# A change to a kernel

A Trainium2 kernel in Tile for eight cores. Each change is traced through the code before it is run; then its result is given, and at the end why.

## The inputs

From the reference program:

~~~python
D_MODEL = 1024
BATCH = 1
SEQ = 2048
DEPTH = 1
PLE_DIM = 256
EXPAND = 2
D_MIX = EXPAND * D_MODEL
GLA_WIDTH = D_MIX // 2
GLA_HEADS = 4
GLA_KEY_WIDTH = GLA_WIDTH // 2
GLA_HEAD_K = GLA_KEY_WIDTH // GLA_HEADS
GLA_HEAD_V = GLA_WIDTH // GLA_HEADS
GLA_GATE_RANK = 16
GLA_GATE_NORMALIZER = 16.0
GLA_CHUNK = 64
SSD_WIDTH = D_MIX - GLA_WIDTH
SSD_HEAD_DIM = 64
SSD_HEADS = SSD_WIDTH // SSD_HEAD_DIM
SSD_GROUPS = 2
SSD_HEADS_PER_GROUP = SSD_HEADS // SSD_GROUPS
SSD_STATE = 128
SSD_CONV = 4
SSD_CHUNK = 64
SSD_CONV_DIM = SSD_WIDTH + 2 * SSD_GROUPS * SSD_STATE
EPS = 1e-6
SPLIT_SIZES = (GLA_KEY_WIDTH, GLA_KEY_WIDTH, GLA_WIDTH, GLA_WIDTH, GLA_GATE_RANK, SSD_WIDTH, SSD_CONV_DIM, SSD_HEADS)
D_IN_PROJ = sum(SPLIT_SIZES)
kernel_name = 'hymba_gla_ssd_hybrid_block'
_first_inputs = setup_float32
_narrow_inputs = setup_float32
~~~

The reference program's inputs, by name, type and shape, before any split over the cores:

~~~text
x: bfloat16 [1, 2048, 1024]
p: bfloat16 [1, 1, 2048, 256]
norm_w: bfloat16 [1, 1024]
w_in: bfloat16 [1, 1024, 5664]
gla_gate_up: bfloat16 [1, 16, 512]
gla_gate_b: bfloat16 [1, 512]
gla_norm_w: bfloat16 [1, 256]
conv_w: bfloat16 [1, 4, 1536]
conv_b: bfloat16 [1, 1536]
dt_bias: bfloat16 [1, 16]
a_log: bfloat16 [1, 16]
d_skip: bfloat16 [1, 16]
ssd_norm_w: bfloat16 [1, 1024]
w_out: bfloat16 [1, 2048, 1024]
w_pe: bfloat16 [1, 256, 1024]
w_pe_gate: bfloat16 [1, 1024, 1024]
pe_norm_w: bfloat16 [1, 1024]
final_norm_w: bfloat16 [1024]
~~~

## The kernel

This version passes the check below. Parts that the changes do not touch are left out, as marked.

~~~python
import numpy as np
import ml_dtypes
import concourse.bass as bass
from concourse import mybir
from concourse.libnrt import PhysicalAddress, get_dma_mask_from_physical, logical_to_physical_core_id
from concourse.kernels.custom_comms.operand import DstId, remote_transfer
BF = mybir.dt.bfloat16
F32 = mybir.dt.float32
AF = mybir.ActivationFunctionType
OP = mybir.AluOpType
AX = ("core_a", "core_b", "hbm")
EPS = 1e-6
ALL = [list(range(8))]
def input_shard_spec():
    return {"p": (None, None, AX, None)}
def _consts():
    t = np.arange(128)
    ident = np.eye(128)
    m1 = (t[:, None] > t[None, :]).astype(np.float32)
    m2 = (t[:, None] <= t[None, :]).astype(np.float32)
    lo = (t <= 63).astype(np.float32)
    m2c = m2 - lo[:, None]
    ones = np.ones((128, 128))
    ext = np.stack([np.ones(128), lo], 1)
    return np.concatenate([ident, m1, m2, m2c, ones, ext], 1).astype(ml_dtypes.bfloat16)
# ... lines 26 to 34 left out
def _plan0(parity):
    phys = [logical_to_physical_core_id(lg, parity, trn_type="TRN2") for lg in range(128)]
    out = {}
    for lg, ps in enumerate(phys):
        pd = phys[lg - lg % 8]
        out[ps] = (lg % 8, pd, get_dma_mask_from_physical(ps, pd))
    return out
def kernel(tc, ins, outs):
    nc = tc.nc
    V, S, G, T, SY = nc.vector, nc.scalar, nc.gpsimd, nc.tensor, nc.sync
    out = outs[0]
    cst_d = nc.inline_tensor(_consts(), name="cst_tab")
    msk_d = nc.inline_tensor(_masks(), name="msk_tab")
    plans = [_plan0(0), _plan0(1)]
    from contextlib import ExitStack
    with ExitStack() as es:
        cp = es.enter_context(tc.sbuf_pool(name="cp", bufs=1))
        wp = es.enter_context(tc.sbuf_pool(name="wp", bufs=1))
        tp = es.enter_context(tc.sbuf_pool(name="tp", bufs=8))
        tq = es.enter_context(tc.sbuf_pool(name="tq", bufs=2))
        dp = es.enter_context(tc.sbuf_pool(name="dp", bufs=12))
        pj = es.enter_context(tc.psum_pool(name="pj", bufs=4))
        pw = es.enter_context(tc.psum_pool(name="pw", bufs=2))
# ... lines 58 to 64 stand in the diff
        x = cp.tile([128, 2, 1024], BF, name="x")
        misc = cp.tile([33, 1024], BF, name="misc")
        xh = misc[0:3, :]
        for c in range(2):
            SY.dma_start(out=x[:, c, :], in_=ins["x"][0, bass.ds(pid * 256 + c * 128, 128), :])
        nhalf = cp.tile([128, 4], F32, name="nhalf")
        G.memset(nhalf[:], -0.5)
        rown = cp.tile([8, 128], BF, name="rown")
        rowc = cp.tile([60, 128], BF, name="rowc")
        rowm = cp.tile([16, 128], BF, name="rowm")
        vec = lambda n: ins[n][0].rearrange("(b p) -> b p", p=128)
        S.dma_start(out=rown[:], in_=vec("norm_w"))
        gup = cp.tile([17, 512], BF, name="gup")
        S.dma_start(out=gup[0:16, :], in_=ins["gla_gate_up"][0])
        S.dma_start(out=gup[16:17, :], in_=ins["gla_gate_b"][0:1, :])
        warm = cp.tile([128, 4], F32, name="warm")
        S.activation(warm[:], nhalf[:], AF.Exp)
        dtb = cp.tile([128, 16], BF, name="dtb")
        alg = cp.tile([128, 16], BF, name="alg")
        G.dma_start(out=dtb[:], in_=ins["dt_bias"][0:1, :].partition_broadcast(128))
        G.dma_start(out=alg[:], in_=ins["a_log"][0:1, :].partition_broadcast(128))
        G.dma_start(out=rowc[0:48, :], in_=ins["conv_w"][0].rearrange("j (b p) -> (j b) p", p=128))
        G.dma_start(out=rowc[48:60, :], in_=vec("conv_b"))
        w_sm = cp.tile([128, 8, 32], BF, name="w_sm")
        win = ins["w_in"][0].rearrange("(k p) n -> p k n", p=128)
        SY.dma_start(out=w_sm[:, :, 0:16], in_=win[:, :, 3072:3088])
        SY.dma_start(out=w_sm[:, :, 16:32], in_=win[:, :, 5648:5664])
        msk = cp.tile([128, 64], F32, name="msk")
        SY.dma_start(out=xh, in_=ins["x"][0, bass.ds(((pid + 7) % 8) * 256 + 253, 3), :])
        SY.dma_start(out=msk[:], in_=msk_d[bass.ds(pid, 1), :].partition_broadcast(128))
        def wload(src, name, slot):
# ... lines 96 to 106 stand in the diff
        SY.dma_start(out=dsk[:], in_=ins["d_skip"][0:1, :].partition_broadcast(128))
        SY.dma_start(out=rowm[0:8, :], in_=vec("pe_norm_w"))
        SY.dma_start(out=rowm[8:16, :], in_=vec("ssd_norm_w"))
        gwr = cp.tile([128, 256], BF, name="gwr")
        SY.dma_start(out=gwr[:], in_=ins["gla_norm_w"][0:1, :].partition_broadcast(128))
        pin = cp.tile([128, 2, 256], BF, name="pin")
# ... lines 113 to 119 stand in the diff
            V.tensor_scalar(ss[0:n, 0:w], ss[0:n, 0:w], 1.0 / width, EPS, op0=OP.mult, op1=OP.add)
            G.tensor_tensor(rs[0:n, :], ss[0:n, 0:w], nhalf[0:n, 0:w], op=OP.pow)
            return rs
        def sumsq(srcs, n, tag):
            ss = tq.tile([128, 4], F32, name="ss" + tag, tag="ss", bufs=4)
            for i, s_ in enumerate(srcs):
                junk = tp.tile([128, 1024], BF, name="junk", tag="jk", bufs=2)
                S.activation(junk[0:n, 0:s_.shape[-1]], s_, AF.Square, accum_out=ss[0:n, i:i + 1])
            return ss
        coln = cp.tile([128, 8], F32, name="coln")
        colc = cp.tile([128, 60], BF, name="colc")
        colb = cp.tile([128, 12], F32, name="colb")
        colm = cp.tile([128, 16], F32, name="colm")
        nw, pnw, sw = coln[:], colm[:, 0:8], colm[:, 8:16]
        def columns(rows, n, *dsts):
            pc = pst([128, 1024], BF)
            T.transpose(pc[:, 0:n], rows[:], ident[0:n, 0:n])
            for d, lo, hi in dsts:
                V.tensor_copy(d[:], pc[:, lo:hi])
        order = tc.manual_schedule(engines={mybir.EngineType.Activation, mybir.EngineType.DVE, mybir.EngineType.Pool})
        order.__enter__()
        rss = []
# ... lines 142 to 157 stand in the diff
        gl = cp.tile([17, 256], BF, name="gl")
        G.memset(gl[:], 1.0)
        ps = pst([128, 512])
        for k in range(8):
            T.matmul(ps[0:16, 0:256], w_sm[:, k, 0:16], own(k), start=(k == 0), stop=(k == 7))
        V.tensor_copy(gl[0:16, :], ps[0:16, 0:256])
        ps = pst([128, 2, 16])
        for c in range(2):
            for k in range(8):
                T.matmul(ps[:, c, :], tok(k, c), w_sm[:, k, 16:32], start=(k == 0), stop=(k == 7))
# ... lines 168 to 180 stand in the diff
        V.tensor_tensor(uT[:, :, 1:4], ps[:, :, 0:3], nw.unsqueeze(2).to_broadcast([128, 8, 3]), op=OP.mult)
        S.activation(warm[:], nhalf[:], AF.Softplus)
        for c in range(2):
            ps = pst([128, 512])
            T.matmul(ps[:], gl[:, c * 128:(c + 1) * 128], gup[:], start=True, stop=True)
            S.activation(la[:, c, :], ps[:], AF.Softplus, scale=-1.0)
            if c == 0:
                S.activation(dt[:], dv[:], AF.Softplus)
                V.scalar_tensor_tensor(abf[:], dt[:], -1.0, an[:].unsqueeze(1).to_broadcast([128, 2, 16]),
                                       op0=OP.mult, op1=OP.mult)
        S.activation(warm[:], nhalf[:], AF.Exp)
        order.__exit__(None, None, None)
        ee = cp.tile([128, 2, 4, 256], BF, name="ee", tag="ee")
        eq, ek = ee[:, 0], ee[:, 1]
        gx = cp.tile([128, 2, 4, 2], F32, name="gx")
        psx = pst([128, 2, 4, 2])
        for c in range(2):
            for h in range(4):
                T.matmul(psx[:, c, h, :], la[:, c, h * 128:(h + 1) * 128], ext, start=True, stop=True)
        V.tensor_scalar(gx[:], psx[:], -1.0 / 16, None, op0=OP.mult)
        ld = cp.tile([128, 12], F32, name="ld")
        V.tensor_tensor(ld[:, 0:4], gx[:, 0, :, 0], gx[:, 1, :, 0], op=OP.add)
        psd = pst([128, 112])
# ... lines 204 to 208 left out
        ldg = cp.tile([128, 8, 12], F32, name="ldg")
        with tc.collective(replica_groups=ALL, shared_outs=[ldg[:]], sems=1) as cc:
            inc = cc.remote_dma_broadcast_einops(ldg[:], ld[:], remote_sem=cc.sems[0],
                                                 repeat="R p f -> S p R f")
            cc.wait_inc(cc.sems[0], inc, acquire=[ldg[:]])
        for c in range(2):
            ps = pst([128, 4, 128])
            for h in range(4):
                T.matmul(ps[:, h, :], la[:, c, h * 128:(h + 1) * 128], m2c, start=True, stop=True)
            S.activation(ek[:, :, c * 128:(c + 1) * 128], ps[:], AF.Exp, scale=0.0625)
            S.activation(eq[:, :, c * 128:(c + 1) * 128], ps[:], AF.Exp, scale=-0.0625)
        T.matmul(psd[:, 0:16], m1, abf[:, 0, :], start=True, stop=True)
        T.matmul(psd[:, 16:32], m1, abf[:, 0, :], start=True, stop=False)
        T.matmul(psd[:, 16:32], ones, abf[:, 1, :], start=False, stop=True)
        T.matmul(psd[:, 32:48], m1, abf[:, 1, :], start=True, stop=True)
        T.matmul(psd[:, 48:64], m2, abf[:, 0, :], start=True, stop=True)
        T.matmul(psd[:, 64:80], m2, abf[:, 1, :], start=True, stop=True)
        T.matmul(psd[:, 80:96], ones, abf[:, 0, :], start=True, stop=True)
        g_lm = cp.tile([128, 2, 4], F32, name="g_lm")
        g_el = cp.tile([128, 2, 4], F32, name="g_el")
        g_em = cp.tile([128, 2, 4], F32, name="g_em")
        g_c1 = cp.tile([128, 4], F32, name="g_c1")
        V.tensor_tensor(g_lm[:], gx[:, :, :, 0], gx[:, :, :, 1], op=OP.subtract)
# ... lines 232 to 237 stand in the diff
        ecum = lambda c: wd[:, 3 + c, :]
# ... lines 239 to 244 stand in the diff
            for i in range(2):
                h = hp * 2 + i
                for k in range(8):
                    T.matmul(ps[:, i, :], wk[:, k, h * 128:(h + 1) * 128], own(k), start=(k == 0), stop=(k == 7))
            V.tensor_tensor(kd[:, hp * 2:hp * 2 + 2, :], ps[:], ek[:, hp * 2:hp * 2 + 2, :], op=OP.mult)
        columns(rowc, 60, (colc, 0, 60), (colb, 48, 60))
        id4 = ident.unsqueeze(1).to_broadcast([128, 4, 128])
        dgs = []
        for b in range(12):
            dg = dp.tile([128, 4, 128], BF, name=f"dg{b}", tag="dg")
            dgs.append(dg)
# ... lines 256 to 277 stand in the diff
                ra = tp.tile([128, 8, 128], BF, name="ra", tag="t2")
                (G if g else V).tensor_tensor(ra[:], abf[:, c, g * 8:(g + 1) * 8].unsqueeze(2).to_broadcast([128, 8, 128]),
                                m2.unsqueeze(1).to_broadcast([128, 8, 128]), op=OP.mult)
                raf = ra[:].rearrange("p h i -> p (h i)")
                ps = pw.tile([128, 1024], F32, name="psw", tag="pw")
# ... lines 283 to 288 stand in the diff
            ps = pst([128, 512])
            for j in range(4):
                T.matmul(ps[:, 0:256], dgc(b, j), xb[:, b, 1 + j:257 + j], start=(j == 0), stop=(j == 3))
            S.activation(bct[:, b - 8, :], ps[:, 0:256], AF.Silu, bias=cbias(b))
        for c in range(2):
            for hf in range(2):
                ps = pst([128, 512])
                T.matmul(ps[:], ones[32:33, :], cbr[:, hf * 512:(hf + 1) * 512], start=True, stop=False)
                for bb in range(4):
                    b = hf * 4 + bb
                    for j in range(4):
                        T.matmul(ps[:, bb * 128:(bb + 1) * 128], xb[:, b, 1 + j + c * 128:129 + j + c * 128],
                                 dgc(b, j), start=False, stop=(bb == 3 and j == 3))
                S.activation(xs[:, c, hf * 512:(hf + 1) * 512], ps[:], AF.Silu)
        btok = cp.tile([128, 2, 2, 128], BF, name="btok")
        ps = pst([128, 2, 2, 128], BF)
        for c in range(2):
            for g in range(2):
# ... lines 307 to 314 stand in the diff
                S.copy(v[:, c, hf * 512:(hf + 1) * 512], ps[:])
        st = cp.tile([128, 2048], BF, name="st", tag="TT")
        xr = lambda c: xs[:, c, :].rearrange("p (h q) -> p h q", h=16)
        bc16 = lambda a: a.unsqueeze(2).to_broadcast([128, 16, 64])
        xe = cp.tile([128, 3, 1024], BF, name="xe", tag="R")
        for i, c in ((1, 0), (2, 1), (0, 0)):
            V.tensor_tensor(xe[:, i, :].rearrange("p (h q) -> p h q", h=16), xr(c), bc16(wd[:, i, :]), op=OP.mult)
        for g in range(2):
            ps = pst([128, 4, 128])
            for tt in range(4):
                t = g * 4 + tt
# ... lines 326 to 368 stand in the diff
            for i in range(2):
                h = hp * 2 + i
                for k in range(8):
                    T.matmul(ps[:, i, :], wq[:, k, h * 128:(h + 1) * 128], own(k), start=(k == 0), stop=(k == 7))
            V.scalar_tensor_tensor(qd[:, hp * 2:hp * 2 + 2, :], ps[:], 128.0 ** -0.5, eq[:, hp * 2:hp * 2 + 2, :],
                                   op0=OP.mult, op1=OP.mult)
        djs = {}
        dj2 = cp.tile([128, 7, 4, 128], BF, name="dj2", tag="Q")
        for q in range(3):
            for j in range(7):
                dj = dj2[:, j] if q == 2 else dp.tile([128, 4, 128], BF, name=f"dj{q}{j}", tag="dg")[:]
                djs[j, q] = dj
                (G if j % 3 == 2 else V).tensor_tensor(
                    dj, id4, cob[:, j, q * 4:q * 4 + 4].unsqueeze(2).to_broadcast([128, 4, 128]), op=OP.mult)
        djt = lambda j, t: djs[j, t // 4][:, t % 4, :]
        sc = cp.tile([128, 2, 4, 128], BF, name="sc")
        G.memset(sc[64:128, :, :, 0:64], 0.0)
        for c in range(2):
            ps = pst([128, 4, 128])
            for h in range(4):
                T.matmul(ps[:, h, 64:128], kd[:, h, c * 128:(c + 1) * 128], qd[:, h, c * 128 + 64:(c + 1) * 128],
                         start=True, stop=True)
                T.matmul(ps[0:64, h, 0:64], kd[:, h, c * 128:c * 128 + 64], qd[:, h, c * 128:c * 128 + 64],
                         start=True, stop=True)
            V.tensor_tensor(sc[:, c, :, 64:128], ps[:, :, 64:128],
                            m2[:, 64:128].unsqueeze(1).to_broadcast([128, 4, 64]), op=OP.mult)
            V.tensor_tensor(sc[0:64, c, :, 0:64], ps[0:64, :, 0:64],
                            m2[0:64, 0:64].unsqueeze(1).to_broadcast([64, 4, 64]), op=OP.mult)
        cbm = cp.tile([128, 2, 2, 128], BF, name="cbm")
        ps = pst([128, 2, 2, 128])
        for c in range(2):
            for g in range(2):
                T.matmul(ps[:, c, g, :], bct[:, g, c * 128:(c + 1) * 128], bct[:, 2 + g, c * 128:(c + 1) * 128],
                         start=True, stop=True)
        V.tensor_tensor(cbm[:].rearrange("p c g i -> p (c g) i"), ps[:].rearrange("p c g i -> p (c g) i"),
                        m2.unsqueeze(1).to_broadcast([128, 4, 128]), op=OP.mult)
        for c in range(2):
            for g in range(2):
                V.tensor_tensor(W[:, c, g], W[:, c, g], cbm[:, c, g, :].unsqueeze(1).to_broadcast([128, 8, 128]),
                                op=OP.mult)
        xdt = cp.tile([128, 2, 1024], BF, name="xdt")
        xsd = xs
        for c in range(2):
            V.tensor_tensor(xdt[:, c, :].rearrange("p (h q) -> p h q", h=16), xr(c), bc16(dt[:, c, :]), op=OP.mult)
# ... lines 413 to 435 stand in the diff
        for h in range(4):
            for j in range(7):
                T.matmul(ps[:, h * 256:(h + 1) * 256], djt(j, h), stg[:, j, h * 256:(h + 1) * 256],
                         start=(j == 0), stop=(j == 6))
        for h in range(4):
            hs = slice(h * 256, (h + 1) * 256)
            S.activation(sig[:, 0, hs], ps[:, hs], AF.Copy, scale=g_em[:, 0, h:h + 1])
        for h in range(4):
            hs = slice(h * 256, (h + 1) * 256)
            V.scalar_tensor_tensor(sig[:, 1, hs], ps[:, hs], g_c1[:, h:h + 1], s0m[:, h, :], op0=OP.mult, op1=OP.add)
        ps = pw.tile([128, 1024], F32, name="psw", tag="pw")
        for t in range(8):
            for j in range(7):
                T.matmul(ps[:, t * 128:(t + 1) * 128], stg[:, j, 1024 + t * 128:1152 + t * 128], djt(j, 4 + t),
                         start=(j == 0), stop=(j == 6))
        for g in range(2):
            gs = slice(g * 512, (g + 1) * 512)
            S.copy(sis[:, 0, gs], ps[:, gs])
        for g in range(2):
            gs = slice(g * 512, (g + 1) * 512)
# ... lines 456 to 471 stand in the diff
                hs = slice(h * 256, (h + 1) * 256)
# ... lines 473 to 489 stand in the diff
                T.matmul(pi[:], bct[:, 2 + g, cs], sis[:, c, gs], start=True, stop=True)
                V.tensor_tensor(yn[:, gs].rearrange("p (h q) -> p h q", h=8), pi[:].rearrange("p (h q) -> p h q", h=8),
                                ecum(c)[:, g * 8:(g + 1) * 8].unsqueeze(2).to_broadcast([128, 8, 64]), op=OP.mult)
                V.tensor_tensor(yn[:, gs], yn[:, gs], xsd[:, c, gs], op=OP.add)
                V.tensor_tensor(yn[:, gs], py[:, gs], yn[:, gs], op=OP.add)
                V.tensor_tensor(yn[:, gs], yn[:, gs], sz[:, c, gs], op=OP.mult)
            rs = rstd(sumsq([yn[:, g * 512:(g + 1) * 512] for g in range(2)], 128, f"y{c}"), 128, 2, 512, f"y{c}")
# ... lines 497 to 519 stand in the diff
                    T.matmul(ps[:], pT[:, k, c * 128:(c + 1) * 128], wpe[:, k, hf * 512:(hf + 1) * 512],
                             start=(k == 0), stop=(k == 1))
                S.copy(pe[:, c, hf * 512:(hf + 1) * 512], ps[:])
        hbs = [tp.tile([128, 1024], BF, name=f"hb{c}", tag="t2") for c in range(2)]
        hTs = [tp.tile([128, 8, 128], BF, name=f"hT{c}", tag="t2") for c in range(2)]
# ... lines 525 to 537 stand in the diff
            V.tensor_tensor(hT[:, hf * 4:hf * 4 + 4, :], ps[:],
                            pnw[:, hf * 4:hf * 4 + 4].unsqueeze(2).to_broadcast([128, 4, 128]), op=OP.mult)
            if hf:
                rs = rstd(sumsq([hb[:]], 128, f"h{c}"), 128, 1, 1024, f"h{c}")
# ... lines 542 to 581 stand in the diff
            mine = tp.tile([128, 1024], BF, name="mine", tag="t2")
            for hf in range(2):
                fs = slice(hf * 512, (hf + 1) * 512)
                V.tensor_tensor(mine[:, fs], hb[:, fs], fnw[:, fs], op=OP.mult)
            for hf in range(2):
# ... lines 587 to 596 stand in the diff
~~~

## The check

Each version is built for the chip and then run in the instruction-level simulator with its race detector on. The run must end, and the outputs must be finite and agree with the reference within bounds. A version can fail by a data race, a semaphore race, a deadlock, NaN or inf, wrong values, a read of memory that it has not written, or a refusal by the build. The simulator fills memory that was never written with NaN and refuses most reads of bytes that still belong to an earlier tile. Tile gives a tile its slot at its first write; tiles of one tag take their slots in the order in which the code first writes them, while other ready work may be reordered; a deadlock over slots is found when the kernel is built.

## Change 1, to the kernel above

~~~diff
--- before.py
+++ after.py
@@ -58,7 +58,7 @@
         def pst(shape, dt=F32):
             return pj.tile(shape, dt, name="ps", tag="pj")
         cst = cp.tile([128, 642], BF, name="cst")
-        SY.dma_start(out=cst[:], in_=cst_d[:, :])
+        S.dma_start(out=cst[:], in_=cst_d[:, :])
         pid = SY.partition_id()
         ident, m1, m2, m2c, ones = (cst[:, i * 128:(i + 1) * 128] for i in range(5))
         ext = cst[:, 640:642]
@@ -96,11 +96,8 @@
             w = wp.tile([128, 8, 512], BF, name=name, offset=slot * 8192)
             SY.dma_start(out=w[:], in_=src)
             return w
-        wk = wload(win[:, :, 512:1024], "wk", 3)
-        wx = [wload(win[:, :, 4112 + i * 512:4112 + (i + 1) * 512], f"wx{i}", i) for i in range(3)]
-        wv = [wload(win[:, :, 1024 + i * 512:1536 + i * 512], f"wv{i}", 4 + i) for i in range(2)]
-        wq = wload(win[:, :, 0:512], "wq", 6)
-        wz = [wload(win[:, :, 3088 + i * 512:3600 + i * 512], f"wz{i}", (7, 8)[i]) for i in range(2)]
+        wk = wload(win[:, :, 512:1024], "wk", 0)
+        wx = [wload(win[:, :, 4112 + i * 512:4112 + (i + 1) * 512], f"wx{i}", (1, 4, 5)[i]) for i in range(3)]
         cbr = misc[32:33, :]
         SY.dma_start(out=cbr, in_=ins["conv_b"][0:1, 0:1024])
         dsk = cp.tile([128, 16], BF, name="dsk")
@@ -113,7 +110,6 @@
         SY.dma_start(out=pin[:], in_=ins["p"][0, 0].rearrange("(c p) n -> p c n", p=128))
         fnw = cp.tile([128, 1024], BF, name="fnw")
         SY.dma_start(out=fnw[:], in_=ins["final_norm_w"].rearrange("(a n) -> a n", a=1).partition_broadcast(128))
-        wg = [wload(win[:, :, 2048 + i * 512:2560 + i * 512], f"wg{i}", 4 + i) for i in range(2)]
         uT = cp.tile([128, 8, 260], BF, name="uT")
         def rstd(ss, n, w, width, tag):
             rs = tq.tile([128, w], F32, name="rs" + tag, tag=f"rs{w}")
@@ -142,16 +138,26 @@
         for c in range(2):
             rss.append(rstd(sumsq([x[:, c, :]], 128, f"x{c}"), 128, 1, 1024, f"x{c}"))
         columns(rown, 8, (coln, 0, 8))
+        rsh = rstd(sumsq([xh], 3, "xh"), 3, 1, 1024, "xh")
         for c in range(2):
             rs = rss[c]
             uc = tp.tile([128, 1024], BF, name="u", tag="t2")
             V.tensor_scalar(uc[:], x[:, c, :], rs[:], None, op0=OP.mult)
-            ps = pst([128, 8, 128], BF)
-            for k in range(8):
-                T.transpose(ps[:, k, :], uc[:, k * 128:(k + 1) * 128], ident)
             for q in range(2):
-                V.tensor_tensor(uT[:, q * 4:q * 4 + 4, 4 + c * 128:132 + c * 128], ps[:, q * 4:q * 4 + 4, :],
-                                nw[:, q * 4:q * 4 + 4].unsqueeze(2).to_broadcast([128, 4, 128]), op=OP.mult)
+                ps = pst([128, 4, 128], BF)
+                for k in range(4):
+                    T.transpose(ps[:, k, :], uc[:, (q * 4 + k) * 128:(q * 4 + k + 1) * 128], ident)
+                if q == 0:
+                    V.tensor_tensor(uT[:, 0:4, 4 + c * 128:132 + c * 128], ps[:],
+                                    nw[:, 0:4].unsqueeze(2).to_broadcast([128, 4, 128]), op=OP.mult)
+                else:
+                    for k in range(4):
+                        S.activation(uT[:, 4 + k, 4 + c * 128:132 + c * 128], ps[:, k, :], AF.Copy,
+                                     scale=nw[:, 4 + k:5 + k])
+        an = cp.tile([128, 16], F32, name="an")
+        S.activation(an[:], alg[:], AF.Exp)
+        uh = tp.tile([128, 1024], BF, name="uh", tag="t2")
+        V.tensor_scalar(uh[0:3, :], xh, rsh[0:3, :], msk[0:3, 63:64], op0=OP.mult, op1=OP.mult)
         cbias = lambda b: colb[:, b:b + 1]
         own = lambda k: uT[:, k, 4:260]
         tok = lambda k, c: uT[:, k, 4 + c * 128:132 + c * 128]
@@ -168,13 +174,8 @@
         dv = cp.tile([128, 2, 16], F32, name="dv")
         dt = cp.tile([128, 2, 16], F32, name="dt")
         abf = cp.tile([128, 2, 16], BF, name="abf")
-        an = cp.tile([128, 16], F32, name="an")
         la = cp.tile([128, 2, 512], BF, name="la")
         V.tensor_tensor(dv[:], ps[:], dtb[:].unsqueeze(1).to_broadcast([128, 2, 16]), op=OP.add)
-        S.activation(an[:], alg[:], AF.Exp)
-        rsh = rstd(sumsq([xh], 3, "xh"), 3, 1, 1024, "xh")
-        uh = tp.tile([128, 1024], BF, name="uh", tag="t2")
-        V.tensor_scalar(uh[0:3, :], xh, rsh[0:3, :], msk[0:3, 63:64], op0=OP.mult, op1=OP.mult)
         ps = pst([128, 8, 4], BF)
         for k in range(8):
             T.transpose(ps[:, k, 0:3], uh[0:3, k * 128:(k + 1) * 128], ident[0:3, 0:3])
@@ -232,6 +233,10 @@
         S.activation(g_lm[:], g_lm[:], AF.Exp)
         S.activation(g_el[:], gx[:, :, :, 0], AF.Exp)
         S.activation(g_em[:], gx[:, :, :, 1], AF.Exp)
+        g_sc = cp.tile([128, 3, 4], F32, name="g_sc")
+        V.tensor_tensor(g_sc[:, 0, :], g_lm[:, 0, :], g_el[:, 1, :], op=OP.mult)
+        V.tensor_copy(g_sc[:, 1, :], g_lm[:, 1, :])
+        V.tensor_tensor(g_sc[:, 2, :], g_lm[:, 0, :], g_em[:, 1, :], op=OP.mult)
         V.tensor_tensor(g_c1[:], g_el[:, 0, :], g_em[:, 1, :], op=OP.mult)
         wd = cp.tile([128, 6, 16], F32, name="wd")
         S.activation(wd[:], psd[:, 0:96].rearrange("p (a h) -> p a h", a=6), AF.Exp)
@@ -239,6 +244,25 @@
         ecl = wd[:, 5, :]
         V.tensor_tensor(wd[:, 0:2, :], wd[:, 0:2, :], dt[:, 0:1, :].to_broadcast([128, 2, 16]), op=OP.mult)
         V.tensor_tensor(wd[:, 2, :], wd[:, 2, :], dt[:, 1, :], op=OP.mult)
+        tmp = cp.tile([128, 7, 12, 8], F32, name="tmp")
+        co = cp.tile([128, 7, 12], F32, name="co")
+        mk = msk[:, 0:56].rearrange("p (j m) -> p j m", j=7)
+        seen = G.tensor_tensor(tmp[:], ldg[:].rearrange("p m c -> p c m").unsqueeze(1).to_broadcast([128, 7, 12, 8]),
+                               mk.unsqueeze(2).to_broadcast([128, 7, 12, 8]), op=OP.mult)
+        V.tensor_reduce(co[:], tmp[:], axis=mybir.AxisListType.X, op=OP.add)
+        cof = co[:].rearrange("p j c -> p (j c)")
+        S.activation(cof, cof, AF.Exp)
+        cob = cp.tile([128, 7, 12], BF, name="cob")
+        V.tensor_tensor(cob[:], co[:], msk[:, 56:63].unsqueeze(2).to_broadcast([128, 7, 12]), op=OP.mult)
+        wv0 = wp.tile([128, 8, 512], BF, name="wv0", offset=2 * 8192)
+        first = SY.dma_start(out=wv0[:], in_=win[:, :, 1024:1536])
+        tc.add_manual_dep(first.ins, seen.ins.name, mybir.DependencyInfo(
+            mybir.DependencyClass.Sync, mybir.DependencyReason.DATA), reason="weights behind the exchange")
+        wv = [wv0, wload(win[:, :, 1536:2048], "wv1", 3)]
+        wq = wload(win[:, :, 0:512], "wq", 6)
+        wg = [wload(win[:, :, 2048:2560], "wg0", 0), None]
+        wz = [wload(win[:, :, 3088 + i * 512:3600 + i * 512], f"wz{i}", (7, 8)[i]) for i in range(2)]
+        wg[1] = wload(win[:, :, 2560:3072], "wg1", 1)
         kd = cp.tile([128, 4, 256], BF, name="kd")
         for hp in range(2):
             ps = pst([128, 2, 256])
@@ -256,22 +280,6 @@
             cwb = colc[:, 0:48].rearrange("p (j b) -> p b j", j=4)[:, b, :]
             (V if b % 3 else G).tensor_tensor(dg[:], id4, cwb.unsqueeze(2).to_broadcast([128, 4, 128]), op=OP.mult)
         dgc = lambda b, j: dgs[b][:, j, :]
-        xb = cp.tile([128, 12, 260], BF, name="xb", tag="Q")
-        for b in range(12):
-            ps = pst([128, 512])
-            for k in range(8):
-                T.matmul(ps[:, 0:259], wx[b // 4][:, k, (b % 4) * 128:(b % 4 + 1) * 128], uT[:, k, 1:260],
-                         start=(k == 0), stop=(k == 7))
-            if b % 2:
-                V.tensor_copy(xb[:, b, 1:260], ps[:, 0:259])
-            else:
-                S.copy(xb[:, b, 1:260], ps[:, 0:259])
-        kt = cp.tile([128, 2, 4, 128], BF, name="kt")
-        for c in range(2):
-            ps = pst([128, 4, 128], BF)
-            for h in range(4):
-                T.transpose(ps[:, h, :], kd[:, h, c * 128:(c + 1) * 128], ident)
-            V.tensor_copy(kt[:, c, :, :], ps[:])
         W = cp.tile([128, 2, 2, 8, 128], BF, name="W", tag="W")
         for c in range(2):
             for g in range(2):
@@ -283,6 +291,25 @@
                 for i in range(2):
                     T.matmul(ps[:, i * 512:(i + 1) * 512], m1, raf[:, i * 512:(i + 1) * 512], start=True, stop=True)
                 S.activation(W[:, c, g].rearrange("p h i -> p (h i)"), ps[:], AF.Exp)
+        xb = cp.tile([128, 12, 260], BF, name="xb", tag="Q")
+        for b in range(12):
+            ps = pst([128, 512])
+            for k in range(8):
+                T.matmul(ps[:, 0:259], wx[b // 4][:, k, (b % 4) * 128:(b % 4 + 1) * 128], uT[:, k, 1:260],
+                         start=(k == 0), stop=(k == 7))
+            if b % 2:
+                V.tensor_copy(xb[:, b, 1:260], ps[:, 0:259])
+            else:
+                S.copy(xb[:, b, 1:260], ps[:, 0:259])
+        ksc = cp.tile([128, 3, 4, 128], BF, name="ksc", tag="S")
+        kt = cp.tile([128, 3, 4, 128], BF, name="kt")
+        for i, c in enumerate((0, 1, 0)):
+            for h in range(4):
+                V.tensor_scalar(ksc[:, i, h, :], kd[:, h, c * 128:(c + 1) * 128], g_sc[:, i, h:h + 1], None, op0=OP.mult)
+            ps = pst([128, 4, 128], BF)
+            for h in range(4):
+                T.transpose(ps[:, h, :], ksc[:, i, h, :], ident)
+            V.tensor_copy(kt[:, i, :, :], ps[:])
         xs = cp.tile([128, 2, 1024], BF, name="xs")
         bct = cp.tile([128, 4, 256], BF, name="bct")
         for b in range(8, 12):
@@ -307,8 +334,8 @@
                 T.transpose(ps[:, c, g, :], bct[:, g, c * 128:(c + 1) * 128], ident)
         V.tensor_copy(btok[:], ps[:])
         v = cp.tile([128, 2, 1024], BF, name="v")
-        for c in range(2):
-            for hf in range(2):
+        for hf in range(2):
+            for c in range(2):
                 ps = pst([128, 512])
                 for k in range(8):
                     T.matmul(ps[:], tok(k, c), wv[hf][:, k, :], start=(k == 0), stop=(k == 7))
@@ -326,43 +353,33 @@
                 T.matmul(ps[:, tt, :], xe[:, 1, t * 128:(t + 1) * 128], btok[:, 0, g, :], start=True, stop=False)
                 T.matmul(ps[:, tt, :], xe[:, 2, t * 128:(t + 1) * 128], btok[:, 1, g, :], start=False, stop=True)
             S.copy(st[:, 1024 + g * 512:1536 + g * 512], ps[:].rearrange("p a b -> p (a b)"))
-        s0g = cp.tile([128, 4, 256], F32, name="s0g", tag="S")
         s0m = cp.tile([128, 4, 256], BF, name="s0m")
-        for c in range(2):
-            for hp in range(2):
-                ps = pst([128, 2, 256])
-                for i in range(2):
-                    h = hp * 2 + i
-                    T.matmul(ps[:, i, :], kt[:, c, h, :], v[:, c, h * 256:(h + 1) * 256], start=True, stop=True)
-                for i in range(2):
-                    h = hp * 2 + i
-                    if c == 0:
-                        V.tensor_scalar(s0g[:, h, :], ps[:, i, :], g_lm[:, 0, h:h + 1], None, op0=OP.mult)
-                        G.tensor_scalar(s0m[:, h, :], s0g[:, h, :], g_em[:, 1, h:h + 1], None, op0=OP.mult)
-                        V.tensor_scalar(s0g[:, h, :], s0g[:, h, :], g_el[:, 1, h:h + 1], None, op0=OP.mult)
-                    else:
-                        V.scalar_tensor_tensor(st[:, h * 256:(h + 1) * 256], ps[:, i, :], g_lm[:, 1, h:h + 1],
-                                               s0g[:, h, :], op0=OP.mult, op1=OP.add)
-        stg = wp.tile([128, 8, 2048], BF, name="stg", offset=0)
+        for hp in range(2):
+            ps = pst([128, 512])
+            for i in range(2):
+                h = hp * 2 + i
+                for c in range(2):
+                    T.matmul(ps[:, i * 256:(i + 1) * 256], kt[:, c, h, :], v[:, c, h * 256:(h + 1) * 256],
+                             start=(c == 0), stop=(c == 1))
+            if hp:
+                S.copy(st[:, 512:1024], ps[:])
+            else:
+                V.tensor_copy(st[:, 0:512], ps[:])
+        stg = wp.tile([128, 8, 2048], BF, name="stg", offset=2 * 8192)
         with tc.collective(replica_groups=ALL, shared_outs=[stg[:]], sems=1) as cc:
             inc = cc.remote_dma_broadcast_einops(stg[:], st[:], remote_sem=cc.sems[0], repeat="R p f -> S p R f")
             cc.wait_inc(cc.sems[0], inc, acquire=[stg[:]])
+        for hp in range(2):
+            ps = pst([128, 2, 256])
+            for i in range(2):
+                h = hp * 2 + i
+                T.matmul(ps[:, i, :], kt[:, 2, h, :], v[:, 0, h * 256:(h + 1) * 256], start=True, stop=True)
+            S.copy(s0m[:, hp * 2:hp * 2 + 2, :], ps[:])
         s0s = cp.tile([128, 1024], BF, name="s0s")
         for g in range(2):
             ps = pst([128, 512])
             T.matmul(ps[:], btok[:, 0, g, :], xe[:, 0, g * 512:(g + 1) * 512], start=True, stop=True)
             S.copy(s0s[:, g * 512:(g + 1) * 512], ps[:])
-        ldv = ldg[:]
-        tmp = cp.tile([128, 7, 12, 8], F32, name="tmp")
-        co = cp.tile([128, 7, 12], F32, name="co")
-        mk = msk[:, 0:56].rearrange("p (j m) -> p j m", j=7)
-        G.tensor_tensor(tmp[:], ldv.rearrange("p m c -> p c m").unsqueeze(1).to_broadcast([128, 7, 12, 8]),
-                        mk.unsqueeze(2).to_broadcast([128, 7, 12, 8]), op=OP.mult)
-        V.tensor_reduce(co[:], tmp[:], axis=mybir.AxisListType.X, op=OP.add)
-        cof = co[:].rearrange("p j c -> p (j c)")
-        S.activation(cof, cof, AF.Exp)
-        cob = cp.tile([128, 7, 12], BF, name="cob")
-        V.tensor_tensor(cob[:], co[:], msk[:, 56:63].unsqueeze(2).to_broadcast([128, 7, 12]), op=OP.mult)
         qd = cp.tile([128, 4, 256], BF, name="qd")
         for hp in range(2):
             ps = pst([128, 2, 256])
@@ -413,23 +430,36 @@
             G.tensor_tensor(xsd[:, c, :].rearrange("p (h q) -> p h q", h=16), xr(c), bc16(dsk[:]), op=OP.mult)
         sz = cp.tile([128, 2, 1024], BF, name="sz")
         sg = cp.tile([128, 2, 1024], BF, name="sg")
-        def zg(c):
-            for dst, ws in ((sg, wg), (sz, wz)):
-                for hf in range(2):
-                    ps = pst([128, 512])
-                    for k in range(8):
-                        T.matmul(ps[:], tok(k, c), ws[hf][:, k, :], start=(k == 0), stop=(k == 7))
-                    S.activation(dst[:, c, hf * 512:(hf + 1) * 512], ps[:], AF.Silu)
-            V.tensor_tensor(sg[:, c, :].rearrange("p (h q) -> p h q", h=4), sg[:, c, :].rearrange("p (h q) -> p h q", h=4),
-                            gwr[:].unsqueeze(1).to_broadcast([128, 4, 256]), op=OP.mult)
-        zg(0)
+        def zg(c, a, hf):
+            dst, ws = ((sg, wg), (sz, wz))[a]
+            fs = slice(hf * 512, (hf + 1) * 512)
+            ps = pst([128, 512])
+            for k in range(8):
+                T.matmul(ps[:], tok(k, c), ws[hf][:, k, :], start=(k == 0), stop=(k == 7))
+            S.activation(dst[:, c, fs], ps[:], AF.Silu)
+            if a == 0:
+                sv = sg[:, c, fs].rearrange("p (h q) -> p h q", h=2)
+                V.tensor_tensor(sv, sv, gwr[:].unsqueeze(1).to_broadcast([128, 2, 256]), op=OP.mult)
+        for a in range(2):
+            for hf in range(2):
+                zg(0, a, hf)
         wpg_d = ins["w_pe_gate"][0].rearrange("(k p) n -> p k n", p=128)
         wpe = cp.tile([128, 2, 1024], BF, name="wpe", tag="ee")
         SY.dma_start(out=wpe[:], in_=ins["w_pe"][0].rearrange("(k p) n -> p k n", p=128))
         wpg = [wload(wpg_d[:, :, 0:512], "wpg0", 6), None]
         wo_d = ins["w_out"][0].rearrange("(a k p) n -> a p k n", a=2, p=128)
-        wo = [[wload(wo_d[a][:, :, i * 512:(i + 1) * 512], f"wo{a}{i}", a + 2 * i)
+        wo = [[wload(wo_d[a][:, :, i * 512:(i + 1) * 512], f"wo{a}{i}", 2 + a + 2 * i)
                for a in range(2)] for i in range(2)]
+        pT = cp.tile([128, 2, 256], BF, name="pT")
+        ps = pst([128, 2, 256], BF)
+        for kk in range(2):
+            for c in range(2):
+                T.transpose(ps[:, kk, c * 128:(c + 1) * 128], pin[:, c, kk * 128:(kk + 1) * 128], ident)
+        V.tensor_scalar(pT[:], ps[:], 0.5, None, op0=OP.mult)
+        pe = cp.tile([128, 2, 1024], BF, name="pe", tag="TT")
+        columns(rowm, 16, (colm, 0, 16))
+        late = tc.manual_schedule(engines={mybir.EngineType.PE})
+        late.__enter__()
         sig = cp.tile([128, 2, 1024], BF, name="sig", tag="P")
         sis = cp.tile([128, 2, 1024], BF, name="sis", tag="S")
         ps = pw.tile([128, 1024], F32, name="psw", tag="pw")
@@ -456,16 +486,9 @@
             V.tensor_tensor(sis[:, 1, gs].rearrange("p (h q) -> p h q", h=8), ps[:, gs].rearrange("p (h q) -> p h q", h=8),
                             ecl[:, g * 8:(g + 1) * 8].unsqueeze(2).to_broadcast([128, 8, 64]), op=OP.mult)
             V.tensor_tensor(sis[:, 1, gs], sis[:, 1, gs], s0s[:, gs], op=OP.add)
-        pT = cp.tile([128, 2, 256], BF, name="pT")
-        ps = pst([128, 2, 256], BF)
-        for kk in range(2):
-            for c in range(2):
-                T.transpose(ps[:, kk, c * 128:(c + 1) * 128], pin[:, c, kk * 128:(kk + 1) * 128], ident)
-        V.tensor_scalar(pT[:], ps[:], 0.5, None, op0=OP.mult)
-        pe = cp.tile([128, 2, 1024], BF, name="pe", tag="TT")
-        columns(rowm, 16, (colm, 0, 16))
         mx = cp.tile([128, 16, 256], BF, name="mx", tag="Q")
-        def mixers(c):
+        ogs, yns, pys = [None, None], [None, None], [None, None]
+        def gla_out(c):
             cs = slice(c * 128, (c + 1) * 128)
             po = pw.tile([128, 1024], F32, name="psw", tag="pw")
             for h in range(4):
@@ -473,17 +496,19 @@
                 T.matmul(po[:, hs], sc[:, c, h, :], v[:, c, hs], start=True, stop=False)
                 T.matmul(po[:, hs], qd[:, h, cs], sig[:, c, hs], start=False, stop=True)
             rs = rstd(sumsq([po[:, h * 256:(h + 1) * 256] for h in range(4)], 128, f"o{c}"), 128, 4, 256, f"o{c}")
-            og = tp.tile([128, 1024], BF, name="og", tag="t2")
+            og = ogs[c] = tp.tile([128, 1024], BF, name="og", tag="t2")
             for h in range(4):
                 hs = slice(h * 256, (h + 1) * 256)
                 V.scalar_tensor_tensor(og[:, hs], po[:, hs], rs[:, h:h + 1], sg[:, c, hs], op0=OP.mult, op1=OP.mult)
-            py = pw.tile([128, 1024], F32, name="psw", tag="pw")
-            for g in range(2):
-                for s in range(8):
-                    h = g * 8 + s
-                    T.matmul(py[:, h * 64:(h + 1) * 64], W[:, c, g, s, :], xdt[:, c, h * 64:(h + 1) * 64],
-                             start=True, stop=True)
-            yn = tp.tile([128, 1024], BF, name="yn", tag="t2")
+        def ssd_in(c):
+            py = pys[c] = pw.tile([128, 1024], F32, name="psw", tag="pw")
+            for h in range(16):
+                T.matmul(py[:, h * 64:(h + 1) * 64], W[:, c, h // 8, h % 8, :], xdt[:, c, h * 64:(h + 1) * 64],
+                         start=True, stop=True)
+        def ssd_out(c):
+            cs = slice(c * 128, (c + 1) * 128)
+            py = pys[c]
+            yn = yns[c] = tp.tile([128, 1024], BF, name="yn", tag="t2")
             for g in range(2):
                 gs = slice(g * 512, (g + 1) * 512)
                 pi = pst([128, 512])
@@ -497,23 +522,20 @@
             for g in range(2):
                 gs = slice(g * 512, (g + 1) * 512)
                 V.tensor_scalar(yn[:, gs], yn[:, gs], rs[:, g:g + 1], None, op0=OP.mult)
-            for a, src in enumerate((og, yn)):
-                ps = pst([128, 8, 128], BF)
-                for k in range(8):
-                    T.transpose(ps[:, k, :], src[:, k * 128:(k + 1) * 128], ident)
-                for q in range(2):
-                    ks = slice(a * 8 + q * 4, a * 8 + q * 4 + 4)
-                    if a:
-                        V.tensor_tensor(mx[:, ks, cs], ps[:, q * 4:q * 4 + 4, :],
-                                        sw[:, q * 4:q * 4 + 4].unsqueeze(2).to_broadcast([128, 4, 128]), op=OP.mult)
-                    else:
-                        S.copy(mx[:, ks, cs], ps[:, q * 4:q * 4 + 4, :])
-        mixers(0)
-        zg(1)
-        mixers(1)
-        wpg[1] = cp.tile([128, 8, 512], BF, name="wpg1", tag="W")
-        SY.dma_start(out=wpg[1][:], in_=wpg_d[:, :, 512:1024])
-        for c in range(2):
+        def mixT(a, c):
+            cs = slice(c * 128, (c + 1) * 128)
+            src = (ogs, yns)[a][c]
+            for q in range(2):
+                ps = pst([128, 4, 128], BF)
+                for k in range(4):
+                    T.transpose(ps[:, k, :], src[:, (q * 4 + k) * 128:(q * 4 + k + 1) * 128], ident)
+                ks = slice(a * 8 + q * 4, a * 8 + q * 4 + 4)
+                if a:
+                    V.tensor_tensor(mx[:, ks, cs], ps[:],
+                                    sw[:, q * 4:q * 4 + 4].unsqueeze(2).to_broadcast([128, 4, 128]), op=OP.mult)
+                else:
+                    S.copy(mx[:, ks, cs], ps[:])
+        def pe_proj(c):
             for hf in range(2):
                 ps = pst([128, 512])
                 for k in range(2):
@@ -525,13 +547,14 @@
         rhs_ = [None, None]
         def oproj(c, hf):
             cs, fs = slice(c * 128, (c + 1) * 128), slice(hf * 512, (hf + 1) * 512)
-            hb, hT = hbs[c], hTs[c]
             ps = pst([128, 512])
             for a in range(2):
                 for k in range(8):
                     T.matmul(ps[:], mx[:, a * 8 + k, cs], wo[hf][a][:, k, :], start=(a == 0 and k == 0),
                              stop=(a == 1 and k == 7))
-            V.tensor_tensor(hb[:, fs], ps[:], x[:, c, fs], op=OP.add)
+            V.tensor_tensor(hbs[c][:, fs], ps[:], x[:, c, fs], op=OP.add)
+        def hT_of(c, hf):
+            hb, hT = hbs[c], hTs[c]
             ps = pst([128, 4, 128], BF)
             for k in range(4):
                 T.transpose(ps[:, k, :], hb[:, (hf * 4 + k) * 128:(hf * 4 + k + 1) * 128], ident)
@@ -542,40 +565,47 @@
                 rhs_[c] = tq.tile([128, 1], F32, name="rh", tag="rh")
                 V.tensor_scalar(rhs_[c][:], rs[:], 0.5, None, op0=OP.mult)
                 V.tensor_tensor(hb[:], hb[:], pe[:, c, :], op=OP.add)
-        fin = [wp.tile([128, 8, 1024], BF, name=f"fin{c}", offset=(4, 7)[c] * 8192) for c in range(2)]
-        groups = ([range(0, 8)], [range(g, g + 2) for g in range(0, 8, 2)])
-        gather = tc.collective(replica_groups=ALL, shared_outs=[fin[0][:], fin[1][:]], sems=5)
+        fin = [wp.tile([128, 8, 1024], BF, name=f"fin{c}", offset=(0, 7)[c] * 8192) for c in range(2)]
+        groups = ((1, 2), (2, 4), (4, 6), (6, 8))
+        late.__exit__(None, None, None)
+        gather = tc.collective(replica_groups=ALL, shared_outs=[fin[0][:], fin[1][:]], sems=8)
         cc = gather.__enter__()
         def send(c, mine):
-            sems = cc.sems[0:1] if c == 0 else cc.sems[1:5]
+            sems = cc.sems[c * 4:c * 4 + 4]
             for arm in tc.SwitchCoreId([mybir.EngineType.Pool], n=256):
                 par = arm.node_id_4 & 1
                 rank, dst, mask = plans[par][arm.pa.phys]
-                to = PhysicalAddress.from_phys(dst)
-                grp = [rank in g for g in groups[c]].index(True)
-                cc.remote_dma_fused([remote_transfer(
-                    dst_ids=[DstId(rid=to.rid, pnc=to.pnc)], dma_engine_mask=mask,
-                    remote_sem=sems[grp].sem, src=mine[:], dst=fin[c][:, rank, :])])
-                if rank == 0:
-                    for g, ranks in enumerate(groups[c]):
-                        peers = [logical_to_physical_core_id(arm.logical + r, par, trn_type="TRN2") for r in ranks]
+                if rank:
+                    to = PhysicalAddress.from_phys(dst)
+                    grp = [lo <= rank < hi for lo, hi in groups].index(True)
+                    cc.remote_dma_fused([remote_transfer(
+                        dst_ids=[DstId(rid=to.rid, pnc=to.pnc)], dma_engine_mask=mask,
+                        remote_sem=sems[grp].sem, src=mine[:], dst=fin[c][:, rank, :])])
+                else:
+                    if c == 0:
+                        cc.wait_entry_barrier(synchronizes=[fin[0][:], fin[1][:]])
+                    for g, (lo, hi) in enumerate(groups):
+                        peers = [logical_to_physical_core_id(arm.logical + r, par, trn_type="TRN2") for r in range(lo, hi)]
                         cc.wait_inc(sems[g], sum(bin(plans[par][q][2]).count("1") for q in peers),
-                                    acquire=[fin[c][:, ranks[0]:ranks[-1] + 1, :]])
+                                    acquire=[fin[c][:, lo:hi, :]])
             ov = out[0].rearrange("(r c p) n -> c p r n", c=2, p=128)[c]
             with tc.If(pid == 0):
-                for r in range(0, 8, 2):
-                    SY.dma_start(out=ov[:, r:r + 2, :], in_=fin[c][:, r:r + 2, :])
-        def gate(c):
+                SY.dma_start(out=ov[:, 0, :], in_=mine[:])
+                for lo, hi in groups:
+                    SY.dma_start(out=ov[:, lo:hi, :], in_=fin[c][:, lo:hi, :])
+        def gate(c, hf):
             hb, hT, rh = hbs[c], hTs[c], rhs_[c]
-            for hf in range(2):
-                fs = slice(hf * 512, (hf + 1) * 512)
-                ps = pst([128, 512])
-                for k in range(8):
-                    T.matmul(ps[:], hT[:, k, :], wpg[hf][:, k, :], start=(k == 0), stop=(k == 7))
-                gt = tp.tile([128, 512], BF, name="gt", tag="gt", bufs=2)
-                S.activation(gt[:], ps[:], AF.Tanh, scale=rh[:])
-                V.tensor_tensor(gt[:], gt[:], pe[:, c, fs], op=OP.mult)
-                V.tensor_tensor(hb[:, fs], hb[:, fs], gt[:], op=OP.add)
+            fs = slice(hf * 512, (hf + 1) * 512)
+            ps = pst([128, 512])
+            for k in range(8):
+                T.matmul(ps[:], hT[:, k, :], wpg[hf][:, k, :], start=(k == 0), stop=(k == 7))
+            gt = tp.tile([128, 512], BF, name="gt", tag="gt", bufs=2)
+            S.activation(gt[:], ps[:], AF.Tanh, scale=rh[:])
+            V.tensor_tensor(gt[:], gt[:], pe[:, c, fs], op=OP.mult)
+            V.tensor_tensor(hb[:, fs], hb[:, fs], gt[:], op=OP.add)
+            return hb
+        def finish(c):
+            hb = hbs[c]
             ss = sumsq([hb[:, 0:512], hb[:, 512:1024]], 128, f"f{c}")
             V.tensor_tensor(ss[:, 0:1], ss[:, 0:1], ss[:, 1:2], op=OP.add)
             rs = rstd(ss, 128, 1, 1024, f"f{c}")
@@ -587,10 +617,39 @@
                 fs = slice(hf * 512, (hf + 1) * 512)
                 V.tensor_scalar(mine[:, fs], mine[:, fs], rs[:], None, op0=OP.mult)
             send(c, mine)
+        late = tc.manual_schedule(engines={mybir.EngineType.PE})
+        late.__enter__()
+        gla_out(0)
+        ssd_in(0)
+        ssd_out(0)
+        zg(1, 0, 0)
+        zg(1, 0, 1)
+        mixT(0, 0)
+        zg(1, 1, 0)
+        gla_out(1)
+        ssd_in(1)
+        ssd_out(1)
+        zg(1, 1, 1)
+        mixT(1, 0)
+        wpg[1] = cp.tile([128, 8, 512], BF, name="wpg1", tag="W")
+        SY.dma_start(out=wpg[1][:], in_=wpg_d[:, :, 512:1024])
         oproj(0, 0)
+        mixT(0, 1)
         oproj(0, 1)
+        hT_of(0, 0)
+        mixT(1, 1)
+        pe_proj(0)
+        hT_of(0, 1)
         oproj(1, 0)
-        gate(0)
+        gate(0, 0)
+        gate(0, 1)
+        finish(0)
+        hT_of(1, 0)
         oproj(1, 1)
-        gate(1)
+        pe_proj(1)
+        hT_of(1, 1)
+        gate(1, 0)
+        gate(1, 1)
+        finish(1)
+        late.__exit__(None, None, None)
         gather.__exit__(None, None, None)
~~~

### Trace

1. The diff, hunk by hunk.
   - `cst` load moves from the SY queue to the S queue.
   - `wp` slots: `wk` 0, `wx` (1, 4, 5). `wv`, `wq`, `wg`, `wz` are loaded later.
   - Early block: `rsh`, `an`, `uh` move up. The `uT` transposes split into two `pj` tiles per chunk, one half evacuated on ScalarE.
   - New `g_sc`. The `tmp`/`co`/`cob` block moves up. `wv0` is tied to `seen` by a manual dependency; `wg0`, `wg1` go to slots 0, 1.
   - `W` moves before `xb`. `ksc` is new (tag `S`), `kt` has three blocks.
   - The `v` loop order swaps. The chunk sum of the GLA state moves into PSUM. `stg` goes to slots 2 to 5.
   - `zg` becomes `zg(c, a, hf)`. `wo` goes to 2 to 5. `pT` and `columns(rowm...)` move up. PE gets a manual schedule.
   - `mixers` splits into `gla_out`, `ssd_in`, `ssd_out`, `mixT`. `pe_proj` and `hT_of` split off.
   - `fin` at slots 0 and 7, `sems=8`, rank 0 no longer sends to itself.
   - A new tail calls all the pieces in one explicit order.

2. Early block, tag `rs1` in `tq` (2 buffers). `rss[0]`, `rss[1]` and now `rsh` are written before `uc` of chunk 0 reads `rss[0]`. Can three tiles on two slots lock up under the fixed Activation, DVE and Pool orders? The Pool `pow` for `xh` waits until `V.tensor_scalar(uc[:], x[:, c, :], rs[:]...)` has read `rss[0]`. On DVE, only the `ss` scaling for `xh` stands before that read, and it needs the ScalarE square, not the Pool `pow`. `uh`, which needs `rsh`, comes after both `uc`. No cycle.

3. The `uT` halves. `S.activation(uT[:, 4 + k, ...], ps[:, k, :], AF.Copy, scale=nw[:, 4 + k:5 + k])` uses a [128, 1] fp32 pointer scale, and the Trainium skill on ScalarE allows per-partition scale operands and PSUM reads. q=0 covers blocks 0 to 3, and q=1 with k=0..3 covers 4 to 7. All eight are written for both chunks.

4. `g_sc` and `kt`. The old state was lm1·S1 + lm0·el1·S0, and `s0m` was lm0·em1·S0. The new scales are index 0 `g_lm0*g_el1`, 1 `g_lm1`, 2 `g_lm0*g_em1`, applied to `kd` of chunks (0, 1, 0). `kd` has the key on partitions, so a per-partition scalar is right. The PSUM group for i=0 ends with c=1 before i=1 starts. The Trainium skill on PSUM says that `first_mm` clears bits of the bank, not data, so the finished first half survives. Values agree.

5. `wp` bytes. A weight is 8·512·2 = 8192 bytes, one slot. `stg` is 8·2048·2 = 32768 bytes, slots 2 to 5, over `wv0`, `wv1`, `wx1`, `wx2`, all read before `st` is complete. `wo` at 2, 3, 4, 5 follows `stg`. `wpg0` at 6 follows `wq`. `fin0` (16384 bytes) is slots 0, 1 over `wg`; `fin1` is slots 7, 8 over `wz`. The range still ends at slot 8. `kt` grows by 1024 bytes and `g_sc` adds 48, so growth is small.

6. `gather.__enter__()` now stands before `zg(1, ...)` reads `wg` and `wz`. Can the ready signal precede those reads? The tile being replaced is released only after all its accessors, and Pool is not under the manual order there, so the signal can be placed after `zg(1, 1, 1)`. How the collective builds that signal is not printed, so this stays a small risk.

7. Sends. Groups (1,2), (2,4), (4,6), (6,8) cover ranks 1 to 7 on four semaphores per chunk, eight in all, and each wait sums the mask bits of exactly those ranks. Row 0 of the output comes from `mine`. `fin[c][:, 0, :]` is neither written nor read.

8. Tag `t2` (8 buffers) in the tail: og0, yn0, og1, yn1, hb0, hT0, hb1, mine0, hT1, mine1. The ninth tile, hT1, needs og0 free; `mixT(0, 0)` stands earlier on PE. Tag `pw` (2 buffers): po0, py0, po1, py1; po1 needs only `og` of chunk 0. Both close.

9. Producers and readers in the tail. The call order is:
   `gla_out(0)`, `ssd_in(0)`, `ssd_out(0)`, `zg(1, 0, 0)`, `zg(1, 0, 1)`, `mixT(0, 0)`, `zg(1, 1, 0)`, `gla_out(1)`, `ssd_in(1)`, `ssd_out(1)`, `zg(1, 1, 1)`.
   - `gla_out(0)` reads `sg[:, 0]`, written by the earlier loop `zg(0, a, hf)`.
   - `ssd_out(0)` reads `sz[:, 0]`, from the same loop.
   - `gla_out(1)` reads `sg[:, 1, 0:1024]`, written by `zg(1, 0, 0)` and `zg(1, 0, 1)`.
   - `ssd_out(1)` runs `V.tensor_tensor(yn[:, gs], yn[:, gs], sz[:, c, gs], op=OP.mult)` for g=0 and g=1. With g=0 it reads `sz[:, 1, 0:512]`, written by `zg(1, 1, 0)`. With g=1 it reads `sz[:, 1, 512:1024]`.

10. Who writes `sz[:, 1, 512:1024]`? In `zg`, `((sg, wg), (sz, wz))[a]` with a=1 selects `sz`, and hf=1 gives `fs` = 512:1024. For c=1 that is only `zg(1, 1, 1)`, which the code places after `ssd_out(1)`. The earlier loop runs `zg(0, a, hf)` only. No other printed line writes `sz`.

11. Could the dependency tracking turn the order round? Dependencies follow the order of the traced accesses: a read traced before the write makes the write wait for the read. `zg(1, 1, 1)`'s Silu is therefore held behind the DVE multiply, on every schedule. `sz` is a `cp` tile with a single buffer and no shared tag, so those bytes hold no earlier value either. The multiply takes 512 columns of all 128 partitions that nothing has written. They are NaN-filled, so NaN would then pass through `yn` into the norm, `mx` and the output.

12. Remaining order. `oproj(0, *)` follows `mixT(0, 0)` and `mixT(1, 0)`. `oproj(1, 0)` follows `mixT(0, 1)` and `mixT(1, 1)`. `pe_proj(c)` precedes `hT_of(c, 1)`, which adds `pe`. `gate(0, 1)` follows the `wpg1` load. All close.

13. Weighing. The collective entry in step 6 is only a possible trouble. The read in step 9 is certain: `ssd_out(1)` consumes the second half of `sz` for chunk 1 one call before it is produced. The forecast is a failure by reading never-written memory, with NaN as the visible consequence.

Verdict before the run: it reads memory that it has not written, or goes out of bounds (chance of passing: 4 in 100).

### Result

The version read memory that it had not written, or went out of bounds.

~~~text
concourse.bass_interp.WorkerFailure: Worker process crashed during simulation: 1 (exit code 1), 2 (exit code 1), 3 (exit code 1), 4 (exit code 1), 5 (exit code 1), 6 (exit code 1), 7 (exit code 1), 8 (exit code 1)
Worker 1 raised RuntimeError: Attempt to read data for sbuf tensor sz_934 (id: 119) accessed memory that's uninitialized
(The other workers' errors are in this exception's `raised`, and on stderr.)
~~~

## Trying a fix

Steps 9 to 11 found this fault: the sz_934 of the message is the tile `sz`, whose chunk 1 columns 512:1024 `ssd_out(1)` reads before `zg(1, 1, 1)`. A repair must trace that writer first; moving the call up one line keeps the tail interleaved.

~~~diff
--- before.py
+++ after.py
@@ -629,6 +629,6 @@
         gla_out(1)
         ssd_in(1)
+        zg(1, 1, 1)
         ssd_out(1)
-        zg(1, 1, 1)
         mixT(1, 0)
         wpg[1] = cp.tile([128, 8, 512], BF, name="wpg1", tag="W")
~~~

Both halves of `sz[:, 1]` are now written before the multiplies in `ssd_out(1)`, and `yn` still precedes `mixT(1, 1)`. The move adds no tile; its single `pj` tile is freed by its Silu, so the fixed PE order should stay free of a cycle. The doubt left is a second fault hidden so far: `gather.__enter__()` is traced before the last reads of `wg` and `wz` under `fin`, or the new four-semaphore sends. Chance of passing: 77 in 100.

The patched version passed the check.

The run confirms the order of the two calls as the fault, and that the entry of `gather` and the new sends, named as doubts, stop no check; the patched version was not run on a chip. It cures the fault and keeps the split tail. It changes one order more than the read needs: on PE the `pi` matmuls of `ssd_out(1)` now stand behind those of `zg(1, 1, 1)`, though the `sz` multiply alone needed the gate. No other printed place shows the slip.

## Why change 1 failed

A read takes only what calls traced before it have written: dependencies follow traced order, so a writer placed later is held behind the read instead of feeding it. The rule comes from the code's call order and is borne out by both runs. Before the change, `zg(1)` filled all of `sz[:, 1]` ahead of `mixers(1)`. A chip would multiply by whatever bytes lay in SBUF, so half of chunk 1's SSD output would be wrong there too (not run).

The trace in hindsight. Steps 9 to 11 decided it, with the right half, writer and order.

Step 5 has the slots right: by (1, 4, 5), slots 4 and 5 hold `wx[1]` and `wx[2]`. Its "all read before `st` is complete" holds in the order of the code. Data flow alone forces it only for `wv` and for blocks 4 to 9 of `xb`; blocks 10 and 11 also read `wx2`, but they go into `bct[:, 2:4]`, which `st` does not use.

Step 2's "only the `ss` scaling for `xh`" is too narrow: the `coln` copy and the `ss` scalings of both chunks also stand on DVE before that read. None of them waits for the Pool `pow` for `xh`, so "No cycle" holds.

Step 13's "NaN as the visible consequence" is false: the simulator refused the read first. The spread of NaN that step 11 describes did not take place for the same reason.

Step 6 rested on an unprinted ready signal. The patched version keeps that `gather.__enter__()` placement and passes, settling it for the simulator only.

To carry over. When a helper is split and its pieces are called in a new hand-written order, list for each call the slices it reads and check that every producing call stands earlier, down to the half-width slice.
